# A change to a kernel

A Trainium2 kernel in raw Bass for eight cores. Each change is traced through the code before it is run; then its result is given, and at the end why.

## The inputs

From the reference program:

~~~python
D_MODEL = 1024
BATCH = 8
SEQ = 2048
DEPTH = 1
DEC_BATCH = 128
DEC_SEQ = 1
PAST_LEN = 16384
PAGE_SIZE = 128
N_META = 16
D_CONV = D_MODEL
CONV_A_W = 3
D_RNN = D_MODEL
N_RNN_HEADS = 16
RNN_HEAD_DIM = D_RNN // N_RNN_HEADS
CONV_B_W = 4
RG_C = 8.0
D_FF = 2816
D_IN = 3 * D_CONV + 2 * D_RNN + 2 * D_MODEL
EPS = 1e-6
kernel_name = "hybrid_shortconv_rglru_macaron_step"
def setup_inputs(seed: int = 0) -> dict:
    key = jax.random.key(seed)
    ks = iter(jax.random.split(key, 40))
    f32 = jnp.float32
    def nrm(shape, scale):
        return jax.random.normal(next(ks), shape, f32) * scale
    def gain(shape):
        return 1.0 + 0.05 * jax.random.normal(next(ks), shape, f32)
    L = DEPTH
    ac = jax.random.uniform(next(ks), (L, D_RNN), f32, 0.9, 0.999)
    a0 = ac ** (1.0 / RG_C)
    lam = jnp.log(a0) - jnp.log1p(-a0)
    return {
        'x_prompt': nrm((BATCH, SEQ, D_MODEL), 1.0),
        'x_sample': nrm((DEC_BATCH, DEC_SEQ, D_MODEL), 1.0),
        'state_conv_a': nrm((L, DEC_BATCH, CONV_A_W - 1, D_CONV), 1.0),
        'state_conv_b': nrm((L, DEC_BATCH, CONV_B_W - 1, D_RNN), 1.0),
        'state_rglru': nrm((L, DEC_BATCH, D_RNN), 0.5),
        'meta_tokens': nrm((N_META, D_MODEL), 1.0),
        'g_ffn1_pre': gain((L, D_MODEL)),
        'g_ffn1_post': gain((L, D_MODEL)),
        'w_ffn1_gate': nrm((L, D_MODEL, D_FF), D_MODEL ** -0.5),
        'w_ffn1_up': nrm((L, D_MODEL, D_FF), D_MODEL ** -0.5),
        'w_ffn1_down': nrm((L, D_FF, D_MODEL), D_FF ** -0.5),
        'g_mix_pre': gain((L, D_MODEL)),
        'g_mix_post': gain((L, D_MODEL)),
        'w_in': nrm((L, D_MODEL, D_IN), D_MODEL ** -0.5),
        'conv_a_w': nrm((L, CONV_A_W, D_CONV), CONV_A_W ** -0.5),
        'w_out_a': nrm((L, D_CONV, D_MODEL), D_CONV ** -0.5),
        'conv_b_w': nrm((L, CONV_B_W, D_RNN), CONV_B_W ** -0.5),
        'conv_b_b': nrm((L, D_RNN), 0.02),
        'w_rg_r': nrm((L, N_RNN_HEADS, RNN_HEAD_DIM, RNN_HEAD_DIM), RNN_HEAD_DIM ** -0.5),
        'b_rg_r': nrm((L, D_RNN), 0.02),
        'w_rg_i': nrm((L, N_RNN_HEADS, RNN_HEAD_DIM, RNN_HEAD_DIM), RNN_HEAD_DIM ** -0.5),
        'b_rg_i': nrm((L, D_RNN), 0.02),
        'rg_lambda': lam,
        'w_out_b': nrm((L, D_RNN, D_MODEL), D_RNN ** -0.5),
        'w_o': nrm((L, D_MODEL, D_MODEL), D_MODEL ** -0.5),
        'g_ffn2_pre': gain((L, D_MODEL)),
        'g_ffn2_post': gain((L, D_MODEL)),
        'w_ffn2_gate': nrm((L, D_MODEL, D_FF), D_MODEL ** -0.5),
        'w_ffn2_up': nrm((L, D_MODEL, D_FF), D_MODEL ** -0.5),
        'w_ffn2_down': nrm((L, D_FF, D_MODEL), D_FF ** -0.5),
    }
~~~

## The kernel

This version passes the check below. Parts that the changes do not touch are left out, as marked.

~~~python
from contextlib import ExitStack
import numpy as np
import concourse.bass as bass
import concourse.mybir as mybir
from concourse.bass_utils import run_bass_kernel_spmd
F32 = mybir.dt.float32
BF16 = mybir.dt.bfloat16
AF = mybir.ActivationFunctionType
ALU = mybir.AluOpType
NCORES = 8
D = 1024
KC = 8
DFF = 2816
HC = 22
NMETA = 16
SEQ = 2048
NSEQ = NMETA + SEQ
NSAMP = 16
NTOK = NSEQ + NSAMP
EPS = 1e-6
RG_C = 8.0
NPV = 17
NST_IN = 96
NST_OUT = 104
NS = 348
STREAMS = [(0, 348, 0), (348, 348, 0), (696, 346, 0), (1042, 346, 0), (1388, 346, 0), (1734, 330, 16)]
NTILE = 3
RING = 31744
RBLK = 256
LAG = 22528
LAG_START = 8192
NWSEM = 12
def _unit_list():
    u = []
    for i in range(11):
        u.append(("GU1", i, 4096))
    for i in range(8):
        u.append(("DN1", i, 2816))
    for i in range(8):
        u.append(("MA", i, 4096))
    for i in range(2):
        u.append(("MG", i, 4096))
    for i in range(8):
        u.append(("MO", i, 4096))
    for i in range(2):
        u.append(("WO", i, 4096))
    for i in range(11):
        u.append(("GU2", i, 4096))
    for i in range(8):
        u.append(("DN2", i, 2816))
    return u
UNIT_LIST = _unit_list()
UNIT_OFF = []
# ... lines 54 to 57 left out
WTOT = _o
NUNITS = len(UNIT_LIST)
def _fm(w, cols):
    kc = w.shape[0] // 128
# ... lines 62 to 65 left out
    for (kind, i, n), off in zip(UNIT_LIST, UNIT_OFF):
# ... lines 67 to 71 left out
        elif kind in ("DN1", "DN2"):
# ... lines 73 to 93 left out
SYNC_LAT = 0.12
ACT_TBL_COST = 1.3
WINDOW = 64
PE_EPS = 0.15
DMA_RATE = 175e3
class Bank:
    def __init__(self):
        self.at = None
        self.ops = []
class PS:
    def __init__(self, bank, n):
        self.bank = bank
        self.n = n
        self.shape = (128, n)
class Op:
    def __init__(self, idx, eng, fn, deps, dur, kind, semkey=None, tbl=None, issue=0.0, xfer=0.0, bank=None):
        self.idx = idx
        self.eng = eng
        self.fn = fn
        self.deps = deps
        self.dur = dur
        self.kind = kind
        self.semkey = semkey
        self.tbl = tbl
        self.issue = issue
        self.xfer = xfer
        self.bank = bank
        self.tag = None
        self.users = []
        self.done = False
        self.qprev = None
        self.qusers = []
        self.nwait = 0
        self.ready = 0.0
        self.start = 0.0
        self.end = 0.0
        self.pos = 0
        self.count = 0
class Sched:
    ENGS = ("pe", "act", "dve", "pool", "sp")
    def __init__(self):
        self.ops = []
        self.last_write = {}
        self.readers = {}
        self.last_dma_on_queue = {}
        self.tag = None
    def _deps(self, reads, writes):
        deps = set()
        for r in reads:
            w = self.last_write.get(r)
            if w is not None:
                deps.add(w)
        for w_ in writes:
            w = self.last_write.get(w_)
            if w is not None:
                deps.add(w)
            deps.update(self.readers.get(w_, ()))
        return deps
    def _commit(self, idx, reads, writes):
        for w in writes:
            self.last_write[w] = idx
# ... lines 155 to 157 left out
        for k in list(writes) + list(reads):
            if isinstance(k, Bank):
                k.ops.append(idx)
    def op(self, engname, fn, reads=(), writes=(), dur=0.5, tbl=None):
        deps = self._deps(reads, writes)
        bank = None
        if engname == "pe":
            for w in writes:
                if isinstance(w, Bank):
                    bank = w
        o = Op(len(self.ops), engname, fn, deps, dur, "c", tbl=tbl, bank=bank)
        o.tag = self.tag
        self.ops.append(o)
        self._commit(o.idx, reads, writes)
        return o.idx
    def dma(self, engname, semkey, fn, nbytes, reads=(), writes=(), extra_deps=()):
        deps = self._deps(reads, writes)
        deps.update(extra_deps)
        issue = 0.7 if engname == "pool" else 0.1
        o = Op(len(self.ops), engname, fn, deps, 2.0, "d", semkey=semkey, issue=issue, xfer=nbytes / DMA_RATE)
        o.qprev = self.last_dma_on_queue.get(engname)
        self.ops.append(o)
        self.last_dma_on_queue[engname] = o.idx
        self._commit(o.idx, reads, writes)
        return o.idx
# ... lines 183 to 186 left out
    def finalize(self):
        ops = self.ops
        for o in ops:
            o.nwait = len(o.deps)
            for d in o.deps:
                ops[d].users.append(o.idx)
# ... lines 193 to 196 left out
        heads = {e: 0 for e in self.ENGS}
        t_free = {e: 0.0 for e in self.ENGS}
        t_dma = 0.0
        cur_tbl = None
        banks = [None] * 8
        order = {e: [] for e in self.ENGS}
        remaining = len(ops)
        def bank_free():
            best = None
            for b in range(8):
                ref = banks[b]
                t = 0.0
                if ref is not None:
                    if not all(ops[i].done for i in ref.ops):
                        continue
                    t = max(ops[i].end for i in ref.ops) + SYNC_LAT
                if best is None or t < best[0]:
                    best = (t, b)
            return best
        def switches(tbl):
            if tbl is None or cur_tbl is None or tbl == cur_tbl:
                return False
            return not (tbl == "tanh" and cur_tbl in ("silu", "gelu"))
        while remaining:
            best = None
            fb = bank_free()
# ... lines 223 to 266 left out
            else:
                o.end = st + o.dur
                t_free[o.eng] = o.end
                if o.eng == "act" and o.tbl is not None:
                    if o.tbl != "tanh":
                        cur_tbl = o.tbl
                    elif cur_tbl not in ("silu", "gelu"):
                        cur_tbl = "silu"
            o.done = True
            order[o.eng].append(o)
            remaining -= 1
# ... lines 278 to 302 left out
        for e in self.ENGS:
            waited = {}
            lst = []
            for o in order[e]:
# ... lines 307 to 320 left out
                for k, v in need.items():
                    if waited.get(k, 0) < v:
                        waits.append((k, v))
                        waited[k] = v
# ... lines 325 to 333 left out
class Stm:
    def __init__(self, sig):
        self.sig = sig
        self.lane = sig % 2
        self.xb = sig % 3
        self.tok0, self.nq, self.nsamp = STREAMS[sig]
        self.n = self.nq + self.nsamp
        self.last = sig == len(STREAMS) - 1
def build_program():
    nc = bass.Bass("TRN2", target_bir_lowering=False)
    xin = nc.dram_tensor("xin", [128, KC * NTOK], F32, kind="ExternalInput").ap()
    stin = nc.dram_tensor("stin", [128, KC * NST_IN], F32, kind="ExternalInput").ap()
    par_d = nc.dram_tensor("par", [128, NPV * 8], F32, kind="ExternalInput").ap()
    wall = nc.dram_tensor("wall", [128, WTOT], F32, kind="ExternalInput").ap()
    wrg_d = nc.dram_tensor("wrg", [128, 2048], F32, kind="ExternalInput").ap()
    yout = nc.dram_tensor("yout", [128, KC * NTOK], F32, kind="ExternalOutput").ap()
    stout = nc.dram_tensor("stout", [128, KC * NST_OUT], F32, kind="ExternalOutput").ap()
    S = Sched()
    with ExitStack() as ctx:
        def sb(name, shape, dt):
            return ctx.enter_context(nc.sbuf_tensor(name, shape, dt))
        NSET = 2
        xs = sb("xs", [128, 3, KC, NS], F32)
        hy = sb("hy", [128, 2, KC * NS], F32)
        big = sb("big", [128, 2, HC * NS], BF16)
        wring = sb("wring", [128, RING], BF16)
        wrgs = sb("wrgs", [128, 2048], BF16)
        par = sb("par_sb", [128, NPV * 8], F32)
        dpar = sb("dpar", [128, 7 * 8], F32)
        ones = sb("ones", [128, 128], BF16)
        cst = sb("cstcol", [128, 2], F32)
        sqb = sb("sqb", [128, 2, 2, NS], BF16)
        sqp = sb("sqp", [128, 2, NS], BF16)
        rstd = sb("rstd", [128, 2, NS], F32)
        rpre = sb("rpre", [128, 2, NS], F32)
        sgb = sb("sgb", [128, 2, 4, NS], F32)
        stT = sb("stT", [128, KC, NST_IN], F32)
        SO = sb("SO", [128, KC, NST_OUT], F32)
        CAR = sb("CAR", [128, KC, 2, 3], F32)
        CARH = sb("CARH", [128, KC], F32)
        XB = sb("XB", [128, NSET, 2, NS + 4], F32)
        cbb = sb("cbb", [128, NSET, NS], F32)
        cbh = sb("cbh", [128, NSET, NS], BF16)
        B1 = sb("B1", [128, NSET, NS], F32)
        B2 = sb("B2", [128, NSET, NS], F32)
        B3 = sb("B3", [128, NSET, NS], F32)
        A2 = sb("A2", [128, NSET, NS], F32)
        P = ctx.enter_context(nc.psum_tensor("P", [128, 8, 512], F32))
        semnames = (["pe", "act", "dve", "pool", "sp", "cpar", "cst", "crg", "so"] +
                    [f"x0p{i}" for i in range(4)] + [f"x{i}" for i in range(3)] +
                    [f"y{i}" for i in range(3)] + [f"yl{i}" for i in range(4)] +
                    [f"w{i}" for i in range(NWSEM)])
        sems = {n: ctx.enter_context(nc.semaphore(n)) for n in semnames}
        HALF = KC * NS // 2
        y32 = [hy[:, s, :].rearrange("p (k t) -> p k t", k=KC) for s in range(2)]
        hbf = [hy[:, s, 0:HALF].bitcast(BF16).rearrange("p (k t) -> p k t", k=KC) for s in range(2)]
        mgbf = [hy[:, s, HALF:2 * HALF].bitcast(BF16).rearrange("p (k t) -> p k t", k=KC) for s in range(2)]
        hid = [big[:, s, :].rearrange("p (k t) -> p k t", k=HC) for s in range(2)]
        m32 = [big[:, s, 0:2 * KC * NS].bitcast(F32).rearrange("p (k t) -> p k t", k=KC) for s in range(2)]
        def R_h(kc, l): return ("hy", kc, l)
        def R_mg(kc, l): return ("hy", 8 + kc, l)
        def R_y32(oc, l): return [("hy", 2 * oc, l), ("hy", 2 * oc + 1, l)]
        def R_hid(hc, l): return ("big", hc, l)
        def R_ya(kc, l): return ("big", kc, l)
        def R_yb(kc, l): return ("big", 8 + kc, l)
        def R_m32(oc, l): return [("big", 2 * oc, l), ("big", 2 * oc + 1, l)]
        def R_xs(kc, sm): return ("xs", sm.xb, kc)
        def pcol(vi, kc):
            return par[:, vi * 8 + kc:vi * 8 + kc + 1]
        def dcol(vi, kc):
            return dpar[:, vi * 8 + kc:vi * 8 + kc + 1]
        def at(x):
            return P[:, x.bank.at, 0:x.n] if isinstance(x, PS) else x
        def rk(x):
            return [x.bank] if isinstance(x, PS) else []
        def fsz(ap):
            n = 1
            for d in ap.shape[1:]:
                n *= d
            return n
        def mm_group(bank, n, lhs_list, rhs_list, reads, start=True, stop=True):
            nk = len(lhs_list)
            def fn(e):
                out = P[:, bank.at, 0:n]
                ins = None
                for k in range(nk):
                    ins = e.matmul(out, lhs_list[k], rhs_list[k],
                                   start=(start and k == 0), stop=(stop and k == nk - 1))
                return ins
            S.op("pe", fn, reads=reads, writes=[bank], dur=nk * (n / 2400.0 + 0.003))
            return PS(bank, n)
        TBL = {AF.Silu: "silu", AF.Gelu_apprx_tanh: "gelu", AF.Exp: "lnexp", AF.Ln: "lnexp", AF.Tanh: "tanh"}
        def act(out, in_, func, reads, writes, bias=None, scale=None):
            kw = {}
            if bias is not None:
                kw["bias"] = bias
            if scale is not None:
                kw["scale"] = scale
            nptr = sum(1 for v in (bias, scale) if v is not None and not isinstance(v, (int, float)))
            return S.op("act", lambda e: e.activation(out=out, in_=at(in_), func=func, **kw),
                        reads=list(reads) + rk(in_), writes=writes, tbl=TBL.get(func),
                        dur=0.165 + (0.0 if isinstance(in_, PS) else 0.03) + 0.093 * nptr + fsz(out) * 0.00083)
        def vdur(out, nsrc):
            return (0.15 + fsz(out) / 960.0) if nsrc >= 2 else (0.19 + fsz(out) / 1800.0)
        def tt(out, in0, in1, op, reads, writes):
            return S.op("dve", lambda e: e.tensor_tensor(out=out, in0=at(in0), in1=at(in1), op=op),
                        reads=list(reads) + rk(in0) + rk(in1), writes=writes, dur=vdur(out, 2))
        def ts(out, in0, s1, s2, op0, op1, reads, writes):
            kw = {} if op1 is None else {"op1": op1}
            return S.op("dve", lambda e: e.tensor_scalar(out=out, in0=in0, scalar1=s1, scalar2=s2, op0=op0, **kw),
                        reads=reads, writes=writes, dur=vdur(out, 1) + (0.05 if op1 is not None else 0.0))
        def stt(out, in0, scalar, in1, op0, op1, reads, writes):
            return S.op("dve", lambda e: e.scalar_tensor_tensor(out=out, in0=at(in0), scalar=scalar, in1=at(in1),
                                                                op0=op0, op1=op1),
                        reads=list(reads) + rk(in0) + rk(in1), writes=writes, dur=vdur(out, 2) + 0.04)
        def scan(out, d0, d1, init, reads, writes):
            return S.op("dve", lambda e: e.tensor_tensor_scan(out=out, data0=d0, data1=d1, initial=init,
                                                              op0=ALU.mult, op1=ALU.add),
                        reads=reads, writes=writes, dur=0.2 + fsz(out) * 0.0021)
        def cp(out, in_, reads, writes):
            return S.op("dve", lambda e: e.tensor_copy(out=out, in_=in_), reads=reads, writes=writes,
                        dur=0.16 + fsz(out) / 1800.0)
        S.op("dve", lambda e: e.memset(ones[:, :], 1.0 / D), writes=["ones"], dur=0.1)
        S.op("dve", lambda e: e.memset(CAR[:, :, :, :], 0.0), writes=[("CAR", j) for j in range(KC)], dur=0.1)
        S.op("dve", lambda e: e.memset(CARH[:, :], 0.0), writes=[("CARH", j) for j in range(KC)], dur=0.1)
        S.op("dve", lambda e: e.memset(SO[:, :, 102:104], 0.0), writes=["SO_c"], dur=0.1)
        def blk(ap, tok0, n):
            return ap[:, KC * tok0:KC * (tok0 + n)].rearrange("p (k t) -> p k t", k=KC)
        def load_stream(sm, parts=1, extra=()):
# ... lines 463 to 473 left out
        def store_stream(sm, parts=1):
# ... lines 475 to 484 left out
        NU = NUNITS * NTILE
        def wkeys(u0, n):
            return [("w", b) for b in range(u0 // RBLK, (u0 + n + RBLK - 1) // RBLK)]
# ... lines 488 to 506 left out
        def ring_retire(g):
            ring["live"] = [x for x in ring["live"] if x[2] != g]
        SM = [Stm(i) for i in range(len(STREAMS))]
        def norm_stats(sm, pre):
            l, n = sm.lane, sm.n
            bank = Bank()
            ps = None
            for kc in range(KC):
                qb = kc % 2
                sq = sqp[:, qb, 0:n] if pre else sqb[:, l, qb, 0:n]
                key = ("sqp", qb) if pre else ("sqb", l, qb)
                act(sq, xs[:, sm.xb, kc, 0:n], AF.Square, [R_xs(kc, sm)], [key])
                ps = mm_group(bank, n, [ones[:, :]], [sq], reads=[key, "ones"],
                              start=(kc == 0), stop=(kc == KC - 1))
            rms_finish(ps, sm, rpre if pre else rstd, "rpre" if pre else "rstd")
        def rms_finish(ps, sm, buf, nm):
            l = sm.lane
            rv, key = buf[:, l, 0:sm.n], (nm, l)
            act(rv, ps, AF.Ln, [], [key], bias=EPS)
            act(rv, rv, AF.Exp, [key], [key], scale=-0.5)
        def norm_apply(sm, gvi, pre):
            l, n = sm.lane, sm.n
            rv, key = (rpre[:, l, 0:n], ("rpre", l)) if pre else (rstd[:, l, 0:n], ("rstd", l))
            for kc in range(KC):
                stt(hbf[l][:, kc, 0:n], xs[:, sm.xb, kc, 0:n], pcol(gvi, kc), rv,
                    ALU.mult, ALU.mult, [R_xs(kc, sm), key, "par"], [R_h(kc, l)])
        def evac_with_stats(ps, bS, sm, oc, dst32, dst_res, gain_col, pre_scale):
            l, n = sm.lane, sm.n
            qb = oc % 2
            sq = sqb[:, l, qb, 0:n]
            act(sq, ps, AF.Square, [], [("sqb", l, qb)], scale=pre_scale)
            act(dst32[l][:, oc, 0:n], ps, AF.Identity, DP_ALL, dst_res(oc, l), scale=gain_col)
            def stats():
                return mm_group(bS, n, [ones[:, :]], [sq], reads=[("sqb", l, qb), "ones"],
                                start=(oc == 0), stop=(oc == KC - 1))
            return stats
        def post_norm_residual(sm, ps, src32, src_res):
            l, n = sm.lane, sm.n
            rms_finish(ps, sm, rstd, "rstd")
            rb = rstd[:, l, 0:n].unsqueeze(1).broadcast_to([128, 2, n])
            for o2 in range(0, KC, 2):
                yv = src32[l][:, o2:o2 + 2, 0:n]
                yk = src_res(o2, l) + src_res(o2 + 1, l)
                xv = xs[:, sm.xb, o2:o2 + 2, 0:n]
                xk = [R_xs(o2, sm), R_xs(o2 + 1, sm)]
                tt(yv, yv, rb, ALU.mult, yk + [("rstd", l)], yk)
                tt(xv, xv, yv, ALU.add, xk + yk, xk)
        LS = [{"bS": None, "pend": None} for _ in range(2)]
        def wv(wp, off, kc_n, cols):
            return wring[:, wp + off:wp + off + kc_n * cols].rearrange("p (k c) -> p k c", k=kc_n)
        def u_gu(sm, u, wp, rk_w):
# ... lines 558 to 570 left out
        def u_dn(sm, oc, wp, rk_w, ghalf):
            l, n = sm.lane, sm.n
            L = LS[l]
# ... lines 574 to 585 left out
        def u_wo(sm, u, wp, rk_w):
            l, n = sm.lane, sm.n
            L = LS[l]
# ... lines 589 to 592 left out
            for bb in range(4):
                oc = 4 * u + bb
                pY = mm_group(Bank(), n, [wo[:, k, bb * 128:(bb + 1) * 128] for k in range(KC)],
                              [mgbf[l][:, k, 0:n] for k in range(KC)],
                              [R_mg(k, l) for k in range(KC)] + rk_w)
                if L["pend"] is not None:
                    L["pend"]()
                gcol = pcol(3, oc) if l == 0 else dcol(6, oc)
                L["pend"] = evac_with_stats(pY, L["bS"], sm, oc, m32, R_m32, gcol, 1.0 if l == 0 else 0.5)
            if u == 1:
                post_norm_residual(sm, L["pend"](), m32, R_m32)
        def u_ma(sm, j, wp, rk_w):
            l, n, nq = sm.lane, sm.n, sm.nq
            q = j % NSET
            w4 = wring[:, wp:wp + 4096].rearrange("p (s k c) -> p s k c", s=4, k=KC)
            rhs = [hbf[l][:, k, 0:n] for k in range(KC)]
            rd = [R_h(k, l) for k in range(KC)] + rk_w
            def grp(sidx):
                return mm_group(Bank(), n, [w4[:, sidx, k, :] for k in range(KC)], rhs, rd)
            p_bx = grp(3)
            p_ac = grp(1)
            p_ax = grp(2)
            p_ab = grp(0)
            kA, kB, kH = ("xa", q), ("xbv", q), ("xh", q)
            xa = XB[:, q, 0, :]
            xb = XB[:, q, 1, :]
            cp(XB[:, q, :, 1:4], CAR[:, j, :, :], [("CAR", j)], [kH])
            act(xb[:, 4:4 + n], p_bx, AF.Identity, [], [kB])
            act(xa[:, 4:4 + n], p_ac, AF.Identity, [], [kA])
            cbk = ("cb", q)
            cv = cbb[:, q, 0:nq]
            ts(cv, xb[:, 1:1 + nq], pcol(9, j), pcol(13, j), ALU.mult, ALU.add, [kB, kH, "par"], [cbk])
            tt(xa[:, 4:4 + n], p_ax, xa[:, 4:4 + n], ALU.mult, [kA], [kA])
            for k in (1, 2, 3):
                stt(cv, xb[:, 1 + k:1 + k + nq], pcol(9 + k, j), cv, ALU.mult, ALU.add, [kB, kH, cbk, "par"], [cbk])
            if sm.nsamp:
                cs = cbb[:, q, nq:n]
                ts(cs, stT[:, j, 32:48], pcol(9, j), pcol(13, j), ALU.mult, ALU.add, ["stT", cbk, "par"], [cbk])
                stt(cs, stT[:, j, 48:64], pcol(10, j), cs, ALU.mult, ALU.add, ["stT", cbk, "par"], [cbk])
                stt(cs, stT[:, j, 64:80], pcol(11, j), cs, ALU.mult, ALU.add, ["stT", cbk, "par"], [cbk])
                stt(cs, xb[:, 4 + nq:4 + n], pcol(12, j), cs, ALU.mult, ALU.add, [kB, cbk, "par"], [cbk])
            act(cbh[:, q, 0:n], cbb[:, q, 0:n], AF.Identity, [cbk], [("cbh", q)])
            p_zr = mm_group(Bank(), n, [wrgs[:, j * 128:(j + 1) * 128]], [cbh[:, q, 0:n]], [("cbh", q), "wrgs"])
            p_zi = mm_group(Bank(), n, [wrgs[:, 1024 + j * 128:1024 + (j + 1) * 128]], [cbh[:, q, 0:n]],
                            [("cbh", q), "wrgs"])
            K1, K2, K3 = ("B1", q), ("B2", q), ("B3", q)
            b1, b2, b3 = B1[:, q, 0:n], B2[:, q, 0:n], B3[:, q, 0:n]
            act(b1, p_zr, AF.Exp, DP_ALL, [K1], scale=-1.0, bias=dcol(0, j))
            act(b2, p_zi, AF.Exp, DP_ALL, [K2], scale=-1.0, bias=dcol(1, j))
            act(b1, b1, AF.Ln, [K1], [K1], bias=1.0)
            act(b1, b1, AF.Exp, [K1], [K1], scale=-1.0)
            act(b3, b1, AF.Exp, [K1] + DP_ALL, [K3], scale=dcol(2, j))
            act(b1, b1, AF.Exp, [K1] + DP_ALL, [K1], scale=dcol(5, j))
            act(b1, b1, AF.Ln, [K1], [K1], bias=1.0, scale=-1.0)
            act(b2, b2, AF.Ln, [K2], [K2], bias=1.0)
            stt(b1, b1, 0.5, b2, ALU.mult, ALU.subtract, [K1, K2], [K1])
            act(b1, b1, AF.Exp, [K1], [K1])
            a2k = ("A2", q)
            av = A2[:, q, 0:nq]
            ts(av, xa[:, 2:2 + nq], pcol(6, j), None, ALU.mult, None, [kA, kH, "par"], [a2k])
            stt(av, xa[:, 3:3 + nq], pcol(7, j), av, ALU.mult, ALU.add, [kA, kH, a2k, "par"], [a2k])
            stt(av, xa[:, 4:4 + nq], pcol(8, j), av, ALU.mult, ALU.add, [kA, a2k, "par"], [a2k])
            if sm.nsamp:
                as_ = A2[:, q, nq:n]
                ts(as_, stT[:, j, 0:16], pcol(6, j), None, ALU.mult, None, ["stT", a2k, "par"], [a2k])
                stt(as_, stT[:, j, 16:32], pcol(7, j), as_, ALU.mult, ALU.add, ["stT", a2k, "par"], [a2k])
                stt(as_, xa[:, 4 + nq:4 + n], pcol(8, j), as_, ALU.mult, ALU.add, [kA, a2k, "par"], [a2k])
            tt(hid[l][:, j, 0:n], p_ab, A2[:, q, 0:n], ALU.mult, [a2k], [R_ya(j, l)])
            if not sm.last:
                cp(CAR[:, j, :, :], XB[:, q, :, 1 + nq:4 + nq], [kA, kB, kH], [("CAR", j)])
            else:
                cp(SO[:, j, 16:32], xa[:, 4 + nq:4 + n], [kA], [("SO", j)])
                cp(SO[:, j, 64:80], xb[:, 4 + nq:4 + n], [kB], [("SO", j)])
                cp(SO[:, j, 96:98], xa[:, 2 + nq:4 + nq], [kA], [("SO", j)])
                cp(SO[:, j, 98:101], xb[:, 1 + nq:4 + nq], [kB], [("SO", j)])
            tt(b2, b1, cbb[:, q, 0:n], ALU.mult, [K1, cbk], [K2])
            scan(B1[:, q, 0:nq], B3[:, q, 0:nq], B2[:, q, 0:nq], CARH[:, j:j + 1], [K3, K2, K1, ("CARH", j)], [K1])
            if sm.nsamp:
                tt(B1[:, q, nq:n], B3[:, q, nq:n], stT[:, j, 80:96], ALU.mult, [K3, "stT", K1], [K1])
                tt(B1[:, q, nq:n], B1[:, q, nq:n], B2[:, q, nq:n], ALU.add, [K2, K1], [K1])
            act(hid[l][:, 8 + j, 0:n], b1, AF.Identity, [K1], [R_yb(j, l)])
            if not sm.last:
                cp(CARH[:, j:j + 1], B1[:, q, nq - 1:nq], [K1], [("CARH", j)])
            else:
                cp(SO[:, j, 80:96], B1[:, q, nq:n], [K1], [("SO", j)])
                cp(SO[:, j, 101:102], B1[:, q, nq - 1:nq], [K1], [("SO", j)])
                if j == KC - 1:
                    out_events.append(S.dma("sp", "so", lambda e: e.dma_start(
                        out=stout.rearrange("p (k t) -> p k t", k=KC), in_=SO[:, :, :]), 128 * KC * NST_OUT * 4,
                        reads=[("SO", jj) for jj in range(KC)] + ["SO_a", "SO_b", "SO_c"]))
        def u_mg(sm, u, wp, rk_w):
# ... lines 684 to 694 left out
        def u_mo(sm, oc, wp, rk_w):
# ... lines 696 to 700 left out
            p_gb = mm_group(Bank(), n, [w4[:, 3, k, :] for k in range(KC)], hr, hrd)
            g1, g2 = 2 * (oc % 2), 2 * (oc % 2) + 1
            k1, k2 = ("sgb", l, g1), ("sgb", l, g2)
            v1, v2 = sgb[:, l, g1, 0:n], sgb[:, l, g2, 0:n]
            for v, k, ps in ((v1, k1, p_ga), (v2, k2, p_gb)):
                if l == 0:
                    act(v, ps, AF.Exp, [], [k], scale=-1.0)
                    act(v, v, AF.Ln, [k], [k], bias=1.0)
                    act(v, v, AF.Exp, [k], [k], scale=-1.0)
                else:
                    act(v, ps, AF.Tanh, [], [k], scale=0.5)
            p_ya = mm_group(Bank(), n, [w4[:, 0, k, :] for k in range(KC)],
                            [hid[l][:, k, 0:n] for k in range(KC)], [R_ya(k, l) for k in range(KC)] + rk_w)
            p_yb = mm_group(Bank(), n, [w4[:, 1, k, :] for k in range(KC)],
                            [hid[l][:, 8 + k, 0:n] for k in range(KC)], [R_yb(k, l) for k in range(KC)] + rk_w)
            for v, k, ps in ((v1, k1, p_ya), (v2, k2, p_yb)):
                if l == 0:
                    tt(v, ps, v, ALU.mult, [k], [k])
                else:
                    stt(v, v, 1.0, ps, ALU.add, ALU.mult, [k], [k])
            tt(mgbf[l][:, oc, 0:n], v1, v2, ALU.add, [k1, k2], [R_mg(oc, l)])
        def run_unit(l, g):
            t, u = divmod(g, NUNITS)
            kind, i, nel = UNIT_LIST[u]
            S.tag = (l, t, kind, i)
            sm = SM[2 * t + l]
            wp = ring["slot"][g]
            kw = wkeys(wp, nel)
            if kind in ("GU1", "GU2"):
                u_gu(sm, i, wp, kw)
            elif kind == "DN1":
                u_dn(sm, i, wp, kw, 3)
                if i == KC - 1:
                    norm_stats(sm, False)
                    norm_apply(sm, 2, False)
            elif kind == "DN2":
                u_dn(sm, i, wp, kw, 4)
                if i == KC - 1:
                    store_stream(sm, 4 if sm.last else 1)
                    nxt = sm.sig + 2
                    if nxt < len(SM):
                        norm_apply(SM[nxt], 0, True)
                    if sm.sig + 3 < len(SM):
                        load_stream(SM[sm.sig + 3])
                        norm_stats(SM[sm.sig + 3], True)
            elif kind == "MA":
                u_ma(sm, i, wp, kw)
            elif kind == "MG":
                u_mg(sm, i, wp, kw)
            elif kind == "MO":
                u_mo(sm, i, wp, kw)
            elif kind == "WO":
                u_wo(sm, i, wp, kw)
                if i == 1:
                    norm_stats(sm, False)
                    norm_apply(sm, 4, False)
# ... lines 757 to 762 left out
        DP_ALL = ["par"] + [f"dpar{i}" for i in range(7)]
        norm_stats(SM[0], True)
        norm_apply(SM[0], 0, True)
        ts(dpar[:, 0:8], par[:, 14 * 8:15 * 8], -1.0, None, ALU.mult, None, ["par"], ["dpar0"])
        ts(dpar[:, 8:16], par[:, 15 * 8:16 * 8], -1.0, None, ALU.mult, None, ["par"], ["dpar1"])
        act(dpar[:, 16:24], par[:, 16 * 8:17 * 8], AF.Exp, ["par"], ["dpar2"], scale=-1.0)
        ts(dpar[:, 16:24], dpar[:, 16:24], 1.0, None, ALU.add, None, ["dpar2"], ["dpar2"])
        act(dpar[:, 16:24], dpar[:, 16:24], AF.Ln, ["dpar2"], ["dpar2"])
        ts(dpar[:, 16:24], dpar[:, 16:24], -RG_C, None, ALU.mult, None, ["dpar2"], ["dpar2"])
        ts(dpar[:, 24:32], par[:, 1 * 8:2 * 8], 0.5, None, ALU.mult, None, ["par"], ["dpar3"])
        ts(dpar[:, 32:40], par[:, 5 * 8:6 * 8], 0.5, None, ALU.mult, None, ["par"], ["dpar4"])
        ts(dpar[:, 40:48], dpar[:, 16:24], 2.0, None, ALU.mult, None, ["dpar2"], ["dpar5"])
        ts(dpar[:, 48:56], par[:, 3 * 8:4 * 8], 0.5, None, ALU.mult, None, ["par"], ["dpar6"])
        norm_stats(SM[1], True)
        norm_apply(SM[1], 0, True)
# ... lines 778 to 818 left out
            def _(e):
                replay("sp", e)
            @block.scalar
            def _(e):
                replay("act", e)
            @block.vector
            def _(e):
                replay("dve", e)
# ... lines 827 to 833 left out
_CACHE = {}
# ... lines 835 to 838 left out
def _blocks():
    return [(t0, nq + ns) for t0, nq, ns in STREAMS]
# ... lines 841 to 843 left out
def _to_fm(x):
    return np.ascontiguousarray(np.concatenate([_fm_block(x[r:r + n]) for r, n in _blocks()], axis=1))
def _unfm_block(a, n):
    return a.reshape(128, KC, n).transpose(2, 1, 0).reshape(n, D)
def _from_fm(y):
    return np.concatenate([_unfm_block(y[:, KC * r:KC * (r + n)], n) for r, n in _blocks()], axis=0)
def kernel(**inputs):
# ... lines 851 to 867 left out
    par = np.stack([np.asarray(v, np.float32).reshape(KC, 128).T for v in vecs], axis=1)
    par = np.ascontiguousarray(par.reshape(128, NPV * 8))
# ... lines 870 to 884 left out
    B = xp.shape[0]
# ... lines 886 to 911 left out
~~~

## The check

Each version is built for the chip and then run in the instruction-level simulator with its race detector on. The run must end, and the outputs must be finite and agree with the reference within bounds. A version can fail by a data race, a semaphore race, a deadlock, NaN or inf, wrong values, a read of memory that it has not written, or a refusal by the build. The simulator fills memory that was never written with NaN and refuses most reads of bytes that still belong to an earlier tile.

## Change 1, to the kernel above

~~~diff
--- before.py
+++ after.py
@@ -23,12 +23,15 @@
 NST_IN = 96
 NST_OUT = 104
 NS = 348
+NH = 352
+NB = 4
 STREAMS = [(0, 348, 0), (348, 348, 0), (696, 346, 0), (1042, 346, 0), (1388, 346, 0), (1734, 330, 16)]
 NTILE = 3
-RING = 31744
+RING = 32768
 RBLK = 256
 LAG = 22528
 LAG_START = 8192
+SQ_SCALE = -0.25 * (1.0 - 2.0 ** -23)
 NWSEM = 12
 def _unit_list():
     u = []
@@ -101,10 +104,13 @@
         self.at = None
         self.ops = []
 class PS:
-    def __init__(self, bank, n):
+    def __init__(self, bank, n, off=0):
         self.bank = bank
         self.n = n
+        self.off = off
         self.shape = (128, n)
+    def cut(self, a, b):
+        return PS(self.bank, b - a, self.off + a)
 class Op:
     def __init__(self, idx, eng, fn, deps, dur, kind, semkey=None, tbl=None, issue=0.0, xfer=0.0, bank=None):
         self.idx = idx
@@ -197,7 +203,7 @@
         heads = {e: 0 for e in self.ENGS}
         t_free = {e: 0.0 for e in self.ENGS}
         t_dma = 0.0
-        cur_tbl = None
+        cur_tbl = frozenset()
         banks = [None] * 8
         order = {e: [] for e in self.ENGS}
         remaining = len(ops)
@@ -214,9 +220,7 @@
                     best = (t, b)
             return best
         def switches(tbl):
-            if tbl is None or cur_tbl is None or tbl == cur_tbl:
-                return False
-            return not (tbl == "tanh" and cur_tbl in ("silu", "gelu"))
+            return tbl is not None and not (tbl & cur_tbl)
         while remaining:
             best = None
             fb = bank_free()
@@ -268,10 +272,7 @@
                 o.end = st + o.dur
                 t_free[o.eng] = o.end
                 if o.eng == "act" and o.tbl is not None:
-                    if o.tbl != "tanh":
-                        cur_tbl = o.tbl
-                    elif cur_tbl not in ("silu", "gelu"):
-                        cur_tbl = "silu"
+                    cur_tbl = (o.tbl & cur_tbl) or o.tbl
             o.done = True
             order[o.eng].append(o)
             remaining -= 1
@@ -354,7 +355,7 @@
             return ctx.enter_context(nc.sbuf_tensor(name, shape, dt))
         NSET = 2
         xs = sb("xs", [128, 3, KC, NS], F32)
-        hy = sb("hy", [128, 2, KC * NS], F32)
+        hy = sb("hy", [128, 2, KC * NH], F32)
         big = sb("big", [128, 2, HC * NS], BF16)
         wring = sb("wring", [128, RING], BF16)
         wrgs = sb("wrgs", [128, 2048], BF16)
@@ -369,14 +370,12 @@
         sgb = sb("sgb", [128, 2, 4, NS], F32)
         stT = sb("stT", [128, KC, NST_IN], F32)
         SO = sb("SO", [128, KC, NST_OUT], F32)
-        CAR = sb("CAR", [128, KC, 2, 3], F32)
+        HAL = sb("HAL", [128, 2, KC, 4], BF16)
         CARH = sb("CARH", [128, KC], F32)
-        XB = sb("XB", [128, NSET, 2, NS + 4], F32)
+        XA = sb("XA", [128, NSET, NS + 4], F32)
         cbb = sb("cbb", [128, NSET, NS], F32)
         cbh = sb("cbh", [128, NSET, NS], BF16)
-        B1 = sb("B1", [128, NSET, NS], F32)
-        B2 = sb("B2", [128, NSET, NS], F32)
-        B3 = sb("B3", [128, NSET, NS], F32)
+        B3x = sb("B3x", [128, 2, NS], F32)
         A2 = sb("A2", [128, NSET, NS], F32)
         P = ctx.enter_context(nc.psum_tensor("P", [128, 8, 512], F32))
         semnames = (["pe", "act", "dve", "pool", "sp", "cpar", "cst", "crg", "so"] +
@@ -384,9 +383,10 @@
                     [f"y{i}" for i in range(3)] + [f"yl{i}" for i in range(4)] +
                     [f"w{i}" for i in range(NWSEM)])
         sems = {n: ctx.enter_context(nc.semaphore(n)) for n in semnames}
-        HALF = KC * NS // 2
+        HALF = KC * NH // 2
         y32 = [hy[:, s, :].rearrange("p (k t) -> p k t", k=KC) for s in range(2)]
-        hbf = [hy[:, s, 0:HALF].bitcast(BF16).rearrange("p (k t) -> p k t", k=KC) for s in range(2)]
+        hpad = [hy[:, s, 0:HALF].bitcast(BF16).rearrange("p (k t) -> p k t", k=KC) for s in range(2)]
+        hbf = [hpad[s][:, :, 4:NH] for s in range(2)]
         mgbf = [hy[:, s, HALF:2 * HALF].bitcast(BF16).rearrange("p (k t) -> p k t", k=KC) for s in range(2)]
         hid = [big[:, s, :].rearrange("p (k t) -> p k t", k=HC) for s in range(2)]
         m32 = [big[:, s, 0:2 * KC * NS].bitcast(F32).rearrange("p (k t) -> p k t", k=KC) for s in range(2)]
@@ -398,12 +398,19 @@
         def R_yb(kc, l): return ("big", 8 + kc, l)
         def R_m32(oc, l): return [("big", 2 * oc, l), ("big", 2 * oc + 1, l)]
         def R_xs(kc, sm): return ("xs", sm.xb, kc)
+        B1 = [sgb[:, s, :, :] for s in range(2)]
+        B2 = [hy[:, s, HALF:2 * HALF].rearrange("p (r t) -> p r t", r=NB) for s in range(2)]
+        def B3(r, l):
+            return B3x[:, l, :] if r == 3 else big[:, l, (16 + 2 * r) * NS:(18 + 2 * r) * NS].bitcast(F32)
+        def R_b1(r, l): return [("sgb", l, r)]
+        def R_b2(r, l): return [R_mg(2 * r, l), R_mg(2 * r + 1, l)]
+        def R_b3(r, l): return [("B3x", l)] if r == 3 else [R_hid(16 + 2 * r, l), R_hid(17 + 2 * r, l)]
         def pcol(vi, kc):
             return par[:, vi * 8 + kc:vi * 8 + kc + 1]
         def dcol(vi, kc):
             return dpar[:, vi * 8 + kc:vi * 8 + kc + 1]
         def at(x):
-            return P[:, x.bank.at, 0:x.n] if isinstance(x, PS) else x
+            return P[:, x.bank.at, x.off:x.off + x.n] if isinstance(x, PS) else x
         def rk(x):
             return [x.bank] if isinstance(x, PS) else []
         def fsz(ap):
@@ -422,7 +429,9 @@
                 return ins
             S.op("pe", fn, reads=reads, writes=[bank], dur=nk * (n / 2400.0 + 0.003))
             return PS(bank, n)
-        TBL = {AF.Silu: "silu", AF.Gelu_apprx_tanh: "gelu", AF.Exp: "lnexp", AF.Ln: "lnexp", AF.Tanh: "tanh"}
+        TBL = {AF.Silu: frozenset(("silu",)), AF.Gelu_apprx_tanh: frozenset(("gelu",)),
+               AF.Exp: frozenset(("exp", "lnexp")), AF.Ln: frozenset(("lnexp",)),
+               AF.Tanh: frozenset(("exp", "silu", "gelu")), AF.Sqrt: frozenset(("sqrt",))}
         def act(out, in_, func, reads, writes, bias=None, scale=None):
             kw = {}
             if bias is not None:
@@ -454,8 +463,9 @@
             return S.op("dve", lambda e: e.tensor_copy(out=out, in_=in_), reads=reads, writes=writes,
                         dur=0.16 + fsz(out) / 1800.0)
         S.op("dve", lambda e: e.memset(ones[:, :], 1.0 / D), writes=["ones"], dur=0.1)
-        S.op("dve", lambda e: e.memset(CAR[:, :, :, :], 0.0), writes=[("CAR", j) for j in range(KC)], dur=0.1)
+        S.op("dve", lambda e: e.memset(HAL[:, 1, :, :], 0.0), writes=[("HAL", 1)], dur=0.1)
         S.op("dve", lambda e: e.memset(CARH[:, :], 0.0), writes=[("CARH", j) for j in range(KC)], dur=0.1)
+        S.op("dve", lambda e: e.memset(cst[:, 0:1], 0.25), writes=["cstq"], dur=0.1)
         S.op("dve", lambda e: e.memset(SO[:, :, 102:104], 0.0), writes=["SO_c"], dur=0.1)
         def blk(ap, tok0, n):
             return ap[:, KC * tok0:KC * (tok0 + n)].rearrange("p (k t) -> p k t", k=KC)
@@ -527,9 +537,15 @@
         def norm_apply(sm, gvi, pre):
             l, n = sm.lane, sm.n
             rv, key = (rpre[:, l, 0:n], ("rpre", l)) if pre else (rstd[:, l, 0:n], ("rstd", l))
+            if gvi == 2:
+                cp(hpad[l][:, :, 0:4], HAL[:, (sm.sig + 1) % 2, :, :], [("HAL", (sm.sig + 1) % 2)],
+                   [R_h(kc, l) for kc in range(KC)])
             for kc in range(KC):
                 stt(hbf[l][:, kc, 0:n], xs[:, sm.xb, kc, 0:n], pcol(gvi, kc), rv,
                     ALU.mult, ALU.mult, [R_xs(kc, sm), key, "par"], [R_h(kc, l)])
+            if gvi == 2:
+                cp(HAL[:, sm.sig % 2, :, :], hpad[l][:, :, sm.nq:sm.nq + 4], [R_h(kc, l) for kc in range(KC)],
+                   [("HAL", sm.sig % 2)])
         def evac_with_stats(ps, bS, sm, oc, dst32, dst_res, gain_col, pre_scale):
             l, n = sm.lane, sm.n
             qb = oc % 2
@@ -597,85 +613,91 @@
                               [R_mg(k, l) for k in range(KC)] + rk_w)
                 if L["pend"] is not None:
                     L["pend"]()
-                gcol = pcol(3, oc) if l == 0 else dcol(6, oc)
-                L["pend"] = evac_with_stats(pY, L["bS"], sm, oc, m32, R_m32, gcol, 1.0 if l == 0 else 0.5)
+                L["pend"] = evac_with_stats(pY, L["bS"], sm, oc, m32, R_m32, dcol(6, oc), 0.5)
             if u == 1:
                 post_norm_residual(sm, L["pend"](), m32, R_m32)
         def u_ma(sm, j, wp, rk_w):
             l, n, nq = sm.lane, sm.n, sm.nq
             q = j % NSET
+            r = j % NB
             w4 = wring[:, wp:wp + 4096].rearrange("p (s k c) -> p s k c", s=4, k=KC)
-            rhs = [hbf[l][:, k, 0:n] for k in range(KC)]
             rd = [R_h(k, l) for k in range(KC)] + rk_w
-            def grp(sidx):
-                return mm_group(Bank(), n, [w4[:, sidx, k, :] for k in range(KC)], rhs, rd)
-            p_bx = grp(3)
-            p_ac = grp(1)
-            p_ax = grp(2)
-            p_ab = grp(0)
-            kA, kB, kH = ("xa", q), ("xbv", q), ("xh", q)
-            xa = XB[:, q, 0, :]
-            xb = XB[:, q, 1, :]
-            cp(XB[:, q, :, 1:4], CAR[:, j, :, :], [("CAR", j)], [kH])
-            act(xb[:, 4:4 + n], p_bx, AF.Identity, [], [kB])
-            act(xa[:, 4:4 + n], p_ac, AF.Identity, [], [kA])
+            def grp(sidx, halo):
+                return mm_group(Bank(), n + halo, [w4[:, sidx, k, :] for k in range(KC)],
+                                [hpad[l][:, k, 4 - halo:4 + n] for k in range(KC)], rd)
+            p_bx = grp(3, 4)
+            p_ac = grp(1, 2)
+            p_ax = grp(2, 2)
+            p_ab = grp(0, 0)
             cbk = ("cb", q)
             cv = cbb[:, q, 0:nq]
-            ts(cv, xb[:, 1:1 + nq], pcol(9, j), pcol(13, j), ALU.mult, ALU.add, [kB, kH, "par"], [cbk])
-            tt(xa[:, 4:4 + n], p_ax, xa[:, 4:4 + n], ALU.mult, [kA], [kA])
-            for k in (1, 2, 3):
-                stt(cv, xb[:, 1 + k:1 + k + nq], pcol(9 + k, j), cv, ALU.mult, ALU.add, [kB, kH, cbk, "par"], [cbk])
+            act(cbb[:, q, 0:n], p_bx.cut(4, 4 + n), AF.Identity, ["par"], [cbk], scale=pcol(12, j), bias=pcol(13, j))
+            kA = ("xa", q)
+            xa = XA[:, q, :]
+            act(xa[:, 0:n + 2], p_ac, AF.Identity, [], [kA])
+            for k in (2, 1, 0):
+                stt(cv, p_bx.cut(1 + k, 1 + k + nq), pcol(9 + k, j), cv, ALU.mult, ALU.add, [cbk, "par"], [cbk])
             if sm.nsamp:
                 cs = cbb[:, q, nq:n]
-                ts(cs, stT[:, j, 32:48], pcol(9, j), pcol(13, j), ALU.mult, ALU.add, ["stT", cbk, "par"], [cbk])
-                stt(cs, stT[:, j, 48:64], pcol(10, j), cs, ALU.mult, ALU.add, ["stT", cbk, "par"], [cbk])
-                stt(cs, stT[:, j, 64:80], pcol(11, j), cs, ALU.mult, ALU.add, ["stT", cbk, "par"], [cbk])
-                stt(cs, xb[:, 4 + nq:4 + n], pcol(12, j), cs, ALU.mult, ALU.add, [kB, cbk, "par"], [cbk])
+                for k in range(3):
+                    stt(cs, stT[:, j, 32 + 16 * k:48 + 16 * k], pcol(9 + k, j), cs, ALU.mult, ALU.add,
+                        ["stT", cbk, "par"], [cbk])
+                act(SO[:, j, 64:80], p_bx.cut(4 + nq, 4 + n), AF.Identity, [], [("SO", j)])
+                act(SO[:, j, 98:101], p_bx.cut(1 + nq, 4 + nq), AF.Identity, [], [("SO", j)])
             act(cbh[:, q, 0:n], cbb[:, q, 0:n], AF.Identity, [cbk], [("cbh", q)])
+            tt(xa[:, 0:n + 2], p_ax, xa[:, 0:n + 2], ALU.mult, [kA], [kA])
             p_zr = mm_group(Bank(), n, [wrgs[:, j * 128:(j + 1) * 128]], [cbh[:, q, 0:n]], [("cbh", q), "wrgs"])
             p_zi = mm_group(Bank(), n, [wrgs[:, 1024 + j * 128:1024 + (j + 1) * 128]], [cbh[:, q, 0:n]],
                             [("cbh", q), "wrgs"])
-            K1, K2, K3 = ("B1", q), ("B2", q), ("B3", q)
-            b1, b2, b3 = B1[:, q, 0:n], B2[:, q, 0:n], B3[:, q, 0:n]
-            act(b1, p_zr, AF.Exp, DP_ALL, [K1], scale=-1.0, bias=dcol(0, j))
-            act(b2, p_zi, AF.Exp, DP_ALL, [K2], scale=-1.0, bias=dcol(1, j))
-            act(b1, b1, AF.Ln, [K1], [K1], bias=1.0)
-            act(b1, b1, AF.Exp, [K1], [K1], scale=-1.0)
-            act(b3, b1, AF.Exp, [K1] + DP_ALL, [K3], scale=dcol(2, j))
-            act(b1, b1, AF.Exp, [K1] + DP_ALL, [K1], scale=dcol(5, j))
-            act(b1, b1, AF.Ln, [K1], [K1], bias=1.0, scale=-1.0)
-            act(b2, b2, AF.Ln, [K2], [K2], bias=1.0)
-            stt(b1, b1, 0.5, b2, ALU.mult, ALU.subtract, [K1, K2], [K1])
-            act(b1, b1, AF.Exp, [K1], [K1])
+            K1, K2, K3 = R_b1(r, l), R_b2(r, l), R_b3(r, l)
+            b1, b2, b3 = B1[l][:, r, 0:n], B2[l][:, r, 0:n], B3(r, l)[:, 0:n]
+            act(b1, p_zr, AF.Tanh, DP_ALL, K1, scale=0.5, bias=dcol(0, j))
+            act(b2, p_zi, AF.Tanh, DP_ALL, K2, scale=0.5, bias=dcol(1, j))
+            act(b3, b1, AF.Exp, K1 + DP_ALL, K3, scale=dcol(5, j), bias=dcol(5, j))
+            act(b1, b1, AF.Exp, K1 + DP_ALL, K1, scale=dcol(2, j), bias=dcol(2, j))
+            stt(b2, b2, 1.0, cbb[:, q, 0:n], ALU.add, ALU.mult, K2 + [cbk], K2)
             a2k = ("A2", q)
             av = A2[:, q, 0:nq]
-            ts(av, xa[:, 2:2 + nq], pcol(6, j), None, ALU.mult, None, [kA, kH, "par"], [a2k])
-            stt(av, xa[:, 3:3 + nq], pcol(7, j), av, ALU.mult, ALU.add, [kA, kH, a2k, "par"], [a2k])
-            stt(av, xa[:, 4:4 + nq], pcol(8, j), av, ALU.mult, ALU.add, [kA, a2k, "par"], [a2k])
+            ts(av, xa[:, 0:nq], pcol(6, j), None, ALU.mult, None, [kA, "par"], [a2k])
+            stt(av, xa[:, 1:1 + nq], pcol(7, j), av, ALU.mult, ALU.add, [kA, a2k, "par"], [a2k])
+            stt(av, xa[:, 2:2 + nq], pcol(8, j), av, ALU.mult, ALU.add, [kA, a2k, "par"], [a2k])
             if sm.nsamp:
                 as_ = A2[:, q, nq:n]
                 ts(as_, stT[:, j, 0:16], pcol(6, j), None, ALU.mult, None, ["stT", a2k, "par"], [a2k])
                 stt(as_, stT[:, j, 16:32], pcol(7, j), as_, ALU.mult, ALU.add, ["stT", a2k, "par"], [a2k])
-                stt(as_, xa[:, 4 + nq:4 + n], pcol(8, j), as_, ALU.mult, ALU.add, [kA, a2k, "par"], [a2k])
+                stt(as_, xa[:, 2 + nq:2 + n], pcol(8, j), as_, ALU.mult, ALU.add, [kA, a2k, "par"], [a2k])
             tt(hid[l][:, j, 0:n], p_ab, A2[:, q, 0:n], ALU.mult, [a2k], [R_ya(j, l)])
+            if sm.last:
+                cp(SO[:, j, 16:32], xa[:, 2 + nq:2 + n], [kA], [("SO", j)])
+                cp(SO[:, j, 96:98], xa[:, nq:2 + nq], [kA], [("SO", j)])
+            if j % NB != NB - 1:
+                return
+            j0 = j - NB + 1
+            b1, b2 = B1[l], B2[l]
+            k1 = [k for x in range(NB) for k in R_b1(x, l)]
+            act(b1[:, :, 0:n], b1[:, :, 0:n], AF.Sqrt, k1 + ["cstq"], k1, scale=SQ_SCALE, bias=cst[:, 0:1])
+            for x in range(0, NB, 2):
+                kp1 = R_b1(x, l) + R_b1(x + 1, l)
+                kp2 = R_b2(x, l) + R_b2(x + 1, l)
+                tt(b2[:, x:x + 2, 0:n], b1[:, x:x + 2, 0:n], b2[:, x:x + 2, 0:n], ALU.mult, kp1 + kp2, kp2)
+                for y in (x, x + 1):
+                    jj = j0 + y
+                    b3 = B3(y, l)
+                    scan(b1[:, y, 0:nq], b3[:, 0:nq], b2[:, y, 0:nq], CARH[:, jj:jj + 1],
+                         R_b3(y, l) + R_b2(y, l) + R_b1(y, l) + [("CARH", jj)], R_b1(y, l))
+                    if sm.nsamp:
+                        tt(b1[:, y, nq:n], b3[:, nq:n], stT[:, jj, 80:96], ALU.mult,
+                           R_b3(y, l) + R_b1(y, l) + ["stT"], R_b1(y, l))
+                        tt(b1[:, y, nq:n], b1[:, y, nq:n], b2[:, y, nq:n], ALU.add, R_b2(y, l) + R_b1(y, l), R_b1(y, l))
+                act(hid[l][:, 8 + j0 + x:10 + j0 + x, 0:n], b1[:, x:x + 2, 0:n], AF.Identity, kp1,
+                    [R_yb(j0 + x, l), R_yb(j0 + x + 1, l)])
+            hk = [("CARH", jj) for jj in range(j0, j0 + NB)]
             if not sm.last:
-                cp(CAR[:, j, :, :], XB[:, q, :, 1 + nq:4 + nq], [kA, kB, kH], [("CAR", j)])
+                cp(CARH[:, j0:j0 + NB], b1[:, :, nq - 1], k1, hk)
             else:
-                cp(SO[:, j, 16:32], xa[:, 4 + nq:4 + n], [kA], [("SO", j)])
-                cp(SO[:, j, 64:80], xb[:, 4 + nq:4 + n], [kB], [("SO", j)])
-                cp(SO[:, j, 96:98], xa[:, 2 + nq:4 + nq], [kA], [("SO", j)])
-                cp(SO[:, j, 98:101], xb[:, 1 + nq:4 + nq], [kB], [("SO", j)])
-            tt(b2, b1, cbb[:, q, 0:n], ALU.mult, [K1, cbk], [K2])
-            scan(B1[:, q, 0:nq], B3[:, q, 0:nq], B2[:, q, 0:nq], CARH[:, j:j + 1], [K3, K2, K1, ("CARH", j)], [K1])
-            if sm.nsamp:
-                tt(B1[:, q, nq:n], B3[:, q, nq:n], stT[:, j, 80:96], ALU.mult, [K3, "stT", K1], [K1])
-                tt(B1[:, q, nq:n], B1[:, q, nq:n], B2[:, q, nq:n], ALU.add, [K2, K1], [K1])
-            act(hid[l][:, 8 + j, 0:n], b1, AF.Identity, [K1], [R_yb(j, l)])
-            if not sm.last:
-                cp(CARH[:, j:j + 1], B1[:, q, nq - 1:nq], [K1], [("CARH", j)])
-            else:
-                cp(SO[:, j, 80:96], B1[:, q, nq:n], [K1], [("SO", j)])
-                cp(SO[:, j, 101:102], B1[:, q, nq - 1:nq], [K1], [("SO", j)])
+                sk = [("SO", jj) for jj in range(j0, j0 + NB)]
+                cp(SO[:, j0:j0 + NB, 80:96], b1[:, :, nq:n], k1, sk)
+                cp(SO[:, j0:j0 + NB, 101:102], b1[:, :, nq - 1:nq], k1, sk)
                 if j == KC - 1:
                     out_events.append(S.dma("sp", "so", lambda e: e.dma_start(
                         out=stout.rearrange("p (k t) -> p k t", k=KC), in_=SO[:, :, :]), 128 * KC * NST_OUT * 4,
@@ -702,22 +724,14 @@
             g1, g2 = 2 * (oc % 2), 2 * (oc % 2) + 1
             k1, k2 = ("sgb", l, g1), ("sgb", l, g2)
             v1, v2 = sgb[:, l, g1, 0:n], sgb[:, l, g2, 0:n]
-            for v, k, ps in ((v1, k1, p_ga), (v2, k2, p_gb)):
-                if l == 0:
-                    act(v, ps, AF.Exp, [], [k], scale=-1.0)
-                    act(v, v, AF.Ln, [k], [k], bias=1.0)
-                    act(v, v, AF.Exp, [k], [k], scale=-1.0)
-                else:
-                    act(v, ps, AF.Tanh, [], [k], scale=0.5)
+            act(v1, p_ga, AF.Tanh, [], [k1], scale=0.5)
+            act(v2, p_gb, AF.Tanh, [], [k2], scale=0.5)
             p_ya = mm_group(Bank(), n, [w4[:, 0, k, :] for k in range(KC)],
                             [hid[l][:, k, 0:n] for k in range(KC)], [R_ya(k, l) for k in range(KC)] + rk_w)
             p_yb = mm_group(Bank(), n, [w4[:, 1, k, :] for k in range(KC)],
                             [hid[l][:, 8 + k, 0:n] for k in range(KC)], [R_yb(k, l) for k in range(KC)] + rk_w)
-            for v, k, ps in ((v1, k1, p_ya), (v2, k2, p_yb)):
-                if l == 0:
-                    tt(v, ps, v, ALU.mult, [k], [k])
-                else:
-                    stt(v, v, 1.0, ps, ALU.add, ALU.mult, [k], [k])
+            stt(v1, v1, 1.0, p_ya, ALU.add, ALU.mult, [k1], [k1])
+            stt(v2, v2, 1.0, p_yb, ALU.add, ALU.mult, [k2], [k2])
             tt(mgbf[l][:, oc, 0:n], v1, v2, ALU.add, [k1, k2], [R_mg(oc, l)])
         def run_unit(l, g):
             t, u = divmod(g, NUNITS)
@@ -763,15 +777,15 @@
         DP_ALL = ["par"] + [f"dpar{i}" for i in range(7)]
         norm_stats(SM[0], True)
         norm_apply(SM[0], 0, True)
-        ts(dpar[:, 0:8], par[:, 14 * 8:15 * 8], -1.0, None, ALU.mult, None, ["par"], ["dpar0"])
-        ts(dpar[:, 8:16], par[:, 15 * 8:16 * 8], -1.0, None, ALU.mult, None, ["par"], ["dpar1"])
+        ts(dpar[:, 0:8], par[:, 14 * 8:15 * 8], 0.5, None, ALU.mult, None, ["par"], ["dpar0"])
+        ts(dpar[:, 8:16], par[:, 15 * 8:16 * 8], 0.5, None, ALU.mult, None, ["par"], ["dpar1"])
         act(dpar[:, 16:24], par[:, 16 * 8:17 * 8], AF.Exp, ["par"], ["dpar2"], scale=-1.0)
         ts(dpar[:, 16:24], dpar[:, 16:24], 1.0, None, ALU.add, None, ["dpar2"], ["dpar2"])
         act(dpar[:, 16:24], dpar[:, 16:24], AF.Ln, ["dpar2"], ["dpar2"])
         ts(dpar[:, 16:24], dpar[:, 16:24], -RG_C, None, ALU.mult, None, ["dpar2"], ["dpar2"])
         ts(dpar[:, 24:32], par[:, 1 * 8:2 * 8], 0.5, None, ALU.mult, None, ["par"], ["dpar3"])
         ts(dpar[:, 32:40], par[:, 5 * 8:6 * 8], 0.5, None, ALU.mult, None, ["par"], ["dpar4"])
-        ts(dpar[:, 40:48], dpar[:, 16:24], 2.0, None, ALU.mult, None, ["dpar2"], ["dpar5"])
+        ts(dpar[:, 40:48], dpar[:, 16:24], 0.5, None, ALU.mult, None, ["dpar2"], ["dpar5"])
         ts(dpar[:, 48:56], par[:, 3 * 8:4 * 8], 0.5, None, ALU.mult, None, ["par"], ["dpar6"])
         norm_stats(SM[1], True)
         norm_apply(SM[1], 0, True)
~~~

### Trace

1. Hunks in order.
- Constants: NH=352, NB=4, RING 31744→32768, SQ_SCALE.
- PS gains `off` and `cut`.
- finalize: `cur_tbl` and `switches` become set-based.
- SBUF: hy grows to KC*NH; CAR→HAL; XB→XA; B1, B2, B3→B3x.
- Views: HALF=1408, hpad, hbf offset by 4; y32 and mgbf rows become 352 wide.
- B1 aliases sgb, B2 the upper half of hy, B3 big or B3x; keys R_b1, R_b2, R_b3.
- `at` uses `off`; TBL becomes sets.
- memsets: HAL[:,1], cst[:,0:1] under "cstq".
- norm_apply: halo copies when gvi==2.
- u_wo: `dcol(6, oc)` and 0.5 on both lanes.
- u_ma: halo matmuls, tanh gates, Sqrt and scans batched per 4.
- u_mo: tanh on both lanes.
- dpar 0, 1, 5 get factor 0.5.

2. SBUF bytes per partition, new version: xs 33408, hy 22528, big 30624, wring 65536, wrgs 4096, par 544, dpar 224, ones 256, cst 8, sqb 2784, sqp 1392, rstd 2784, rpre 2784, sgb 11136, stT 3072, SO 3328, HAL 128, CARH 32, XA 2816, cbb 2784, cbh 1392, B3x 2784, A2 2784. Sum 197224. Growth: +256 +2048 −64 −2816 −5568 = −6144, so the footprint falls below that of the passing kernel.

3. PSUM shapes. p_bx has n+4 ≤ 352 columns, within 512. The rhs `hpad[l][:, k, 4 - halo:4 + n]` ends at 352 at most, the row width. Starts at elements 0, 2, 4 of a 704-byte row are element-aligned. Each DVE op has one PSUM input at most: `stt(cv, p_bx.cut(...), ..., cv)`, `tt(xa, p_ax, xa)`, `stt(v1, v1, 1.0, p_ya)`.

4. Do two engines touch bank p_bx at once? ACT reads it in `act(cbb..., p_bx.cut(4, 4 + n))`; the three DVE stt read it after, chained by cbk. On the last stream two more ACT reads, `act(SO[:, j, 64:80], p_bx.cut(...))` and `SO[:, j, 98:101]`, list only the bank as read and ("SO", j) as write. `_deps` adds no reader-to-reader edge, so they may overlap the DVE stt reads on stream 5. The Trainium skill, "PSUM — Partial Sum Buffer", states that ScalarE and VectorE reading one bank and quadrant together is a collision on the chip. The reader bookkeeping in `_commit` and the wait building in finalize are left out. Whether the race detector counts two reads is not shown; both are reads, so values in the simulator are unaffected. This stays a possible fault.

5. Do hy keys match bytes? ("hy", i) now covers fp32 columns 176i..176i+176. hpad row kc is 352 bf16 = key kc. mgbf row kc is key 8+kc. y32 row oc is 352 fp32 = keys 2oc, 2oc+1. B2 row r is 352 fp32 from HALF = keys 8+2r, 9+2r, which is R_b2. All agree.

6. B3 in big. r=0,1,2 cover hid rows 16–17, 18–19, 20–21, 696 bf16 = 348 fp32, byte offsets multiples of 4, keys R_hid match. In the mixer ya takes rows 0–7 and yb rows 8–15. m32 covers rows 0–15. u_mg lines are left out. Rows 16–21 are written by `act(b3, ...)` before each scan; r=3 uses B3x per lane. B1 key ("sgb", l, r) equals u_mo's key. For j=4, `act(b1, p_zr, ...)` writes K1 and so follows the readers of batch 0 through `_deps`.

7. Halo. Stream 0: reads HAL[1], zeroed by the memset; writes HAL[0] from `hpad[:, :, 348:352]`, tokens 344..347. Stream 1 reads HAL[0], writes HAL[1]; stream 2 reads HAL[1]. Stream 5 writes `hpad[:, :, 330:334]`, initialised. The trace order of lanes is in left-out lines: lane 1 trails by LAG, less than a tile, so stream s−1's DN1 end precedes stream s's under that reading. A zero halo gives zero projections, since no bias enters these matmuls, matching the former zero CAR. The halo copy writes R_h keys before the stt writes, so it follows y32 readers.

8. Conv indices. p_bx column c is token c−4. Tap 12 uses `cut(4, 4+n)`, token t; tap 9+k uses `cut(1+k, ...)`, token t−3+k. Samples get tap 12 plus bias from the act and taps 9–11 from stT 32:80, as before. SO 98:101 are columns 1+nq..3+nq, tokens nq−3..nq−1. xa column c is token c−2: taps 6, 7, 8 at offsets 0, 1, 2; `xa[:, nq:2 + nq]` is tokens nq−2, nq−1. Indices match the old code.

9. Gate algebra. With c = −8·softplus(−λ) in dpar2 and T = tanh(0.5z+0.5b), r = (1+T)/2. b3 = exp(0.5c·T+0.5c) = exp(c·r) = a, using dpar5 = 0.5c. b1 = exp(c·T+c) = a². Sqrt gives sqrt(0.25 − 0.25(1−2⁻²³)a²) ≈ 0.5·sqrt(1−a²); b2 = (1+T_i)·cb = 2i·cb; the product is sqrt(1−a²)·i·cb. T ≥ −1 and c<0 keep a² ≤ 1, so the argument is not negative. The b3 act reads K1 before the in-place write, ordered on the key. u_mo yields twice the merge on both lanes; u_wo scales by 0.5 and dcol(6)=0.5·par3, the path lane 1 had.

10. cst column 0. `cst` existed and semaphore "cst" exists, yet no printed line of the old kernel uses cst. The new memset writes `cst[:, 0:1]` under "cstq" and the Sqrt reads it under that key. Whether left-out lines (757–762, u_mg) write that column under another name cannot be seen; no printed line does.

11. Batch, j=3 and j=7. j0=0 and 4. Scans for jj=0..3 start from CARH[jj], zeroed at first; `cp(CARH[:, j0:j0 + NB], b1[:, :, nq - 1], k1, hk)` has shape [128,4] on both sides, stride 348. hid rows 8+j0+x..: 8–9, 10–11, 12–13, 14–15. cbb slot q is consumed by the b2 stt inside the same unit, so deferral does not need it. The SO store at j=7 follows all ("SO", jj) writes; every SO column written before is still written. Does CARH order across streams? Stream s writes it at j=3, stream s+1 reads at its j=3, traced later.

12. Scheduler sets. `switches` affects estimated times; `tbl & cur_tbl` works on frozensets, Square and Identity give None. The call of `switches` in finalize is left out. Bank lifetimes: p_bx, p_ac, p_ax, p_ab are released by ops that need no further bank, except none waits on p_zr; six banks per unit as before. RING=32768 is 128 blocks of 256; ring_fill is left out.

13. Weighing. No printed line yields a certain fault. The riskiest new accesses are the ACT reads of p_bx on stream 5 beside DVE reads (step 4), possible only and read against read, and the aliasing of B2/B3 onto hy and big, closed by R_b2 and R_b3 in `_deps`. The forecast is a pass, with a PSUM bank conflict as the likeliest alternative.

Verdict before the run: it passes the check (chance of passing: 66 in 100).

### Result

The version failed with a data race.

~~~text
PsumBankConflict: PSUM bank conflict (core 0): DVE READ(P) and the earlier Activation READ(P) both use PSUM bank 5, partitions 0-31, and nothing orders them: the earlier instruction is Activation instruction #1026 and engine DVE is only synchronized with Activation instructions through #1024.
Prior Instruction I-2488 : ACT Activation out=[dt.float32@SO_set+98:[[832, 128], [1, 3]]] in=[dt.float32@P_set+2891:[[4096, 128], [1, 3]], 0, 1, 0] func=ActivationFunctionType.Identity  update:S[act]++1
Current Instruction I-5335 : DVE TensorScalarPtr out=[dt.float32@cbb_set:[[696, 128], [1, 330]]] in=[dt.float32@P_set+2563:[[4096, 128], [1, 330]], dt.float32@par_sb_set+88:[[136, 128], [1, 1]], dt.float32@cbb_set:[[696, 128], [1, 330]]] op0=AluOpType.mult reverse0=False op1=AluOpType.add reverse1=False apply_transpose=False is_tensor_scalar_addr=False is_scalar_tensor_tensor=True is_tensor_tensor_scan=False negate_second_output=False  update:S[dve]++1
~~~

## Trying a fix

Step 4 found it. Activation #1026 reads P+2891, bank 5 column 331, which is `p_bx.cut(1 + nq, 4 + nq)` with nq=330. The DVE read at P+2563 is column 3 of that bank, the k=2 tap with `pcol(11, 0)`. Both SO copies need `cbk` as a read, placing them after the whole tap chain.

~~~diff
--- before.py
+++ after.py
@@ -643,6 +643,6 @@
                     stt(cs, stT[:, j, 32 + 16 * k:48 + 16 * k], pcol(9 + k, j), cs, ALU.mult, ALU.add,
                         ["stT", cbk, "par"], [cbk])
-                act(SO[:, j, 64:80], p_bx.cut(4 + nq, 4 + n), AF.Identity, [], [("SO", j)])
-                act(SO[:, j, 98:101], p_bx.cut(1 + nq, 4 + nq), AF.Identity, [], [("SO", j)])
+                act(SO[:, j, 64:80], p_bx.cut(4 + nq, 4 + n), AF.Identity, [cbk], [("SO", j)])
+                act(SO[:, j, 98:101], p_bx.cut(1 + nq, 4 + nq), AF.Identity, [cbk], [("SO", j)])
             act(cbh[:, q, 0:n], cbb[:, q, 0:n], AF.Identity, [cbk], [("cbh", q)])
             tt(xa[:, 0:n + 2], p_ax, xa[:, 0:n + 2], ALU.mult, [kA], [kA])
~~~

The last `cbk` writer before the two copies is the final sample `stt`, and every tap before it reads and writes `cbk`, so ACT waits for all DVE reads of `p_bx`. No later DVE instruction reads that bank. The first ACT read already precedes the taps through the same key. No space or semaphore is added. What remains is a fault the early stop hid, such as wrong values from the new gates or a left-out line; that weighs less. Chance of passing: 85 in 100.

The patched version passed the check.

The run confirms that the `cbk` edge ends the conflict, and the check found no second fault; the patched version was not run on a chip. The patch cures the fault and gives up only the overlap of the two copies with the taps and sample `stt` lines. "Both SO copies need `cbk`" is false: the second copy already follows the first through `("SO", j)`. No other printed bank has readers on two engines.

## Why change 1 failed

The rule that decides the case comes from the Trainium skill, "PSUM — Partial Sum Buffer": two engines on one bank and quadrant collide, reads against reads included, even at disjoint columns. `_deps` ties a read only to the last writer. On a chip an overlap gives status 1004 and mostly wrong read data.

In the kernel before the change, ACT alone read `p_bx`, into `xb`, and the SO copies read SBUF.

The trace in hindsight. Step 4 found the pair, noted that `_deps` adds no reader-to-reader edge and cited the collision rule. It then discounted the finding: "both are reads, so values in the simulator are unaffected. This stays a possible fault." It left open whether a read-against-read pair would be reported. The failure list names a data race without exempting two reads, and the cited page counts reads against reads and reports wrong data for colliding readers.

Step 13 gave the finding too little weight with "No printed line yields a certain fault". The conflict was not certain from the printed lines, since incidental waits could have ordered the pairs. But the printed `reads` and `writes` show the missing edge: the SO copies share only the bank with the `stt` chain, for each of j=0..7 on stream 5, and nothing printed orders all eight. The forecast should have been a failure by a data race on the bank of `p_bx`.

The byte sum 197224 and the growth of −6144 in step 2 recount correctly, and the patched version passed with the indices of steps 5 to 11 unchanged.

To carry over. When a change leaves a matmul result in PSUM and reads it from both ScalarE and VectorE, list every reader of the bank and find an edge, or a chain of edges, between each cross-engine pair that shares a 32-partition quadrant. A dependency tracker that orders reads only after the writer supplies no such edge by itself, and such a pair left unordered counts as a conflict although both only read.
